# A change to a kernel

A Trainium2 kernel in Tile. Each change is traced through the code before it is run; then its result is given, and at the end why.

## The inputs

From the reference program:

~~~python
D_MODEL = 1024
BATCH = 1
SEQ = 512
DEPTH = 2
HEAD_DIM = 64
ATTN_SCALE = HEAD_DIM ** -0.5
ROPE_THETA = 10000.0
Q_BLOCK = 128
NEG_INF = -1e30
NORM_EPS = 1e-6
A_HEADS = D_MODEL // (4 * HEAD_DIM)
A_KV_HEADS = max(1, A_HEADS // 2)
A_WINDOW = 128
B_HEADS = D_MODEL // (4 * HEAD_DIM)
B_KV_HEADS = 1
CMP_STRIDE = 16
CMP_LEN = 2 * CMP_STRIDE
CMP_HIDDEN = 4 * HEAD_DIM
SLC_LEN = 64
SLC_TOPK = 16
NSA_WINDOW = 512
SLC_FORCED_SCORE = 1e9
C_HEAD_DIM = 128
C_HEADS = D_MODEL // (2 * C_HEAD_DIM)
CONV_WIDTH = 4
GDN_CHUNK = 64
D_FF_RAW = -(-8 * D_MODEL // 3)
D_FF = -(-D_FF_RAW // 256) * 256
A_Q = A_HEADS * HEAD_DIM
A_KV = A_KV_HEADS * HEAD_DIM
B_Q = B_HEADS * HEAD_DIM
B_KV = B_KV_HEADS * HEAD_DIM
B_GATES = 3 * B_HEADS
C_QK = C_HEADS * C_HEAD_DIM
MIX_WIDTH = A_Q + B_Q + C_QK
IN_SPLITS = (A_Q, A_KV, A_KV, B_Q, B_KV, B_KV, B_KV, B_KV, B_KV, B_KV, B_GATES, 3 * C_QK, C_QK, C_HEADS, C_HEADS)
IN_WIDTH = sum(IN_SPLITS)
_drawn_inputs = setup_inputs
def setup_inputs(seed: int = 0) -> dict:
    key = jax.random.key(seed)
    ks = jax.random.split(key, 24)
    f32 = jnp.float32
    L, D = DEPTH, D_MODEL
    cmp_in = CMP_LEN * HEAD_DIM
    def nrm(k, shape, scale):
        return jax.random.normal(k, shape, f32) * scale
    dt = jnp.exp(jax.random.uniform(ks[16], (L, C_HEADS), f32, math.log(1e-3), math.log(1e-1)))
    return {
        'x': nrm(ks[0], (BATCH, SEQ, D), 1.0),
        'c': nrm(ks[1], (BATCH, D), 1.0),
        'norm_mix': 1.0 + nrm(ks[2], (L, D), 0.1),
        'norm_ffn': 1.0 + nrm(ks[3], (L, D), 0.1),
        'ada_w': nrm(ks[4], (L, D, 6 * D), 0.5 * D ** -0.5),
        'ada_b': nrm(ks[5], (L, 6 * D), 0.01),
        'w_in': nrm(ks[6], (L, D, IN_WIDTH), D ** -0.5),
        'attn_sinks': nrm(ks[7], (L, A_HEADS), 1.0),
        'cmp_k_w1': nrm(ks[8], (L, cmp_in, CMP_HIDDEN), cmp_in ** -0.5),
        'cmp_k_w2': nrm(ks[9], (L, CMP_HIDDEN, HEAD_DIM), CMP_HIDDEN ** -0.5),
        'cmp_v_w1': nrm(ks[10], (L, cmp_in, CMP_HIDDEN), cmp_in ** -0.5),
        'cmp_v_w2': nrm(ks[11], (L, CMP_HIDDEN, HEAD_DIM), CMP_HIDDEN ** -0.5),
        'cmp_pe_k': nrm(ks[12], (L, CMP_LEN, HEAD_DIM), 0.1),
        'cmp_pe_v': nrm(ks[13], (L, CMP_LEN, HEAD_DIM), 0.1),
        'gdn_conv_w': nrm(ks[14], (L, CONV_WIDTH, 3 * C_QK), CONV_WIDTH ** -0.5),
        'gdn_A_log': jnp.log(jax.random.uniform(ks[15], (L, C_HEADS), f32, 1.0, 16.0)),
        'gdn_dt_bias': dt + jnp.log(-jnp.expm1(-dt)),
        'gdn_norm': 1.0 + nrm(ks[17], (L, C_HEAD_DIM), 0.1),
        'w_out': nrm(ks[18], (L, MIX_WIDTH, D), MIX_WIDTH ** -0.5),
        'w_gate_up': nrm(ks[19], (L, D, 2 * D_FF), D ** -0.5),
        'w_down': nrm(ks[20], (L, D_FF, D), D_FF ** -0.5),
        'final_norm': 1.0 + nrm(ks[21], (D,), 0.1),
    }
def setup_inputs(seed=0):
    import zlib
    import numpy as np
    out = dict(_drawn_inputs(seed))
    spreads = {}
    factors = {'ada_b': 3.952,
     'attn_sinks': 33.305,
     'cmp_k_w1': 5.295,
     'cmp_k_w2': 5.023,
     'cmp_pe_k': 8.0,
     'cmp_pe_v': 8.0,
     'gdn_A_log': 3.808,
     'gdn_norm': 3.222}
    for name, (base, spread) in spreads.items():
        noise = np.random.default_rng([zlib.crc32(name.encode()), seed]).standard_normal(out[name].shape)
        drawn = base * np.exp(spread * noise) if base else spread * noise
        out[name] = jnp.asarray(drawn.astype(out[name].dtype))
    for name, factor in factors.items():
        out[name] = (out[name] * factor).astype(out[name].dtype)
    return out
~~~

## The kernel

This version passes the check below. Parts that the changes do not touch are left out, as marked.

~~~python
from contextlib import ExitStack
import numpy as np
import concourse.bass as bass
import concourse.tile as tile
from concourse import mybir
F32 = mybir.dt.float32
F32R = mybir.dt.float32r
AF = mybir.ActivationFunctionType
OP = mybir.AluOpType
AX = mybir.AxisListType
PSUM = bass.MemoryType.PSUM
D = 1024
S = 512
DEPTH = 2
NK = 8
NB = 4
NH = 4
HD = 64
CD = 128
D_FF = 2816
NF = D_FF // 128
NCMP = 31
CMPW = 32
EPS = 1e-6
NEG = -1e30
SCALE = HD ** -0.5
AQ, AK, AV, BQ, BKC, BKS, BVS, BKW, BVW, CQKV, CZ, CAB = (
    0, 256, 384, 512, 768, 896, 960, 1024, 1088, 1164, 2700, 3212)
_CONST = {}
def _consts():
# ... lines 31 to 61 left out
    at, cols = {}, 0
    for name, a in parts.items():
        at[name] = (cols, a.shape[1])
        cols += a.shape[1]
    return np.ascontiguousarray(np.concatenate(list(parts.values()), axis=1)), at
CONSTS, CONST_AT = _consts()
def trunk(ctx, tc, I, out, dbg=None):
    nc = tc.nc
    V, A, G, T = nc.vector, nc.scalar, nc.gpsimd, nc.tensor
    dbg = dbg or {}
    cp = ctx.enter_context(tc.tile_pool(name="cp", bufs=1))
    xp = ctx.enter_context(tc.tile_pool(name="xp", bufs=1))
    b8 = ctx.enter_context(tc.tile_pool(name="b8", bufs=1))
    wr = ctx.enter_context(tc.tile_pool(name="wr", bufs=2))
    wp = ctx.enter_context(tc.tile_pool(name="wp", bufs=2))
    c8 = ctx.enter_context(tc.tile_pool(name="c8", bufs=1))
    ab = ctx.enter_context(tc.tile_pool(name="ab", bufs=3))
    s2 = ctx.enter_context(tc.tile_pool(name="s2", bufs=16))
    sm = ctx.enter_context(tc.tile_pool(name="sm", bufs=1))
    ps = ctx.enter_context(tc.tile_pool(name="ps", bufs=3, space=PSUM))
    BANKS = dict(mm=2, gd=2, tp=2, po=2)
    def P(tag, name):
        return ps.tile([128, 512], F32, tag=tag, name=name, bufs=BANKS[tag])
    SLOTS = dict(u=6, g=4, vn=1, ot=1, st=1, pt=2)
    SLOT_OF = dict(ssq="st", vn="vn", ot="ot", st="st", ptt="pt", ee="pt")
    for n in ("gsq", "dt", "td", "pq", "p64", "osq", "kd"):
        SLOT_OF[n] = "g"
    def S2(name, dt=F32):
        tag = SLOT_OF.get(name, "u")
        return s2.tile([128, 512], dt, tag=tag, name=name, bufs=SLOTS[tag])
    def B8(tag, name, shape=(128, 4, 512), dt=F32):
        n = int(np.prod(shape[1:]))
        t = b8.tile([128, 2048], dt, tag=tag, name=name)
        t = t[:, :n]
        if len(shape) == 3:
            t = t.rearrange("p (a b) -> p a b", a=shape[1])
        return t
    def small(name, n, bufs=2):
        return sm.tile([128, n], F32, tag=name, name=name, bufs=bufs)
    def mm(o, l, r, start=True, stop=True):
        return T.matmul(o, l, r, start=start, stop=stop)
    def view4(t):
        return t.rearrange("p (a b) -> p a b", a=4)
    cst = cp.tile([128, CONST_AT["eye16"][0]], F32, name="cst")
    def const(name):
        a, n = CONST_AT[name]
        return cst[:, a:a + n]
    ident = const("ident")
    nv = 113 + 8
    vrow = [S2(f"vrow{l}") for l in range(DEPTH)]
    vcol = [cp.tile([128, nv], F32, name=f"vcol{l}") for l in range(DEPTH)]
    mods = [cp.tile([128, 48], F32, name=f"mods{l}") for l in range(DEPTH)]
    na = [cp.tile([128, 8], F32, name=f"na{i}") for i in range(2 * DEPTH)]
    hsc = cp.tile([128, DEPTH, 12], F32, name="hsc")
    mhalf = cp.tile([128, 16], F32, name="mhalf")
    onesd = cp.tile([128, 2], F32, name="onesd")
    scol = cp.tile([128, 8], F32, name="scol")
    cst_ = [cp.tile([128, 128], F32, name=f"cs{j}") for j in range(2)]
    xws = [cp.tile([128, 2, 4, 32], F32, name=f"xw{j}") for j in range(2)]
    kc = cp.tile([128, 64], F32, name="kc")
    vcb = cp.tile([128, 2, 128], F32, name="vcb")
    for t in cst_ + xws + [kc, vcb]:
        G.memset(t, 0.0)
    def rows(ap, n):
        return ap.rearrange("(r c) -> r c", c=128)[:n]
    nc.sync.dma_start(cst[:, 0:128], I["consts"][:, 0:128])
    nc.sync.dma_start(vrow[0][113:121, :128], rows(I["c"][0], 8))
    def load_vrows(l):
        v = vrow[l]
        nc.sync.dma_start(v[0:8, :128], rows(I["norm_mix"][l], 8))
        nc.sync.dma_start(v[8:16, :128], rows(I["norm_ffn"][l], 8))
        nc.sync.dma_start(v[16:64, :128], rows(I["ada_b"][l], 48))
        nc.sync.dma_start(v[64:112, :128], I["gdn_conv_w"][l].rearrange("w (r c) -> (w r) c", c=128))
        nc.sync.dma_start(v[112:113, :128], rows(I["gdn_norm"][l], 1))
    load_vrows(0)
    xin = [B8(f"q{2 + j}", f"xin{j}", (128, 2, 1024)) for j in range(2)]
    for j in range(2):
        nc.sync.dma_start(xin[j], I["x"][0, 256 * j:256 * j + 256].rearrange("(b p) c -> p b c", p=128))
    V.memset(mhalf, -0.5)
    V.memset(onesd, 1.0 / D)
    def turn_vrows(l, n):
        p = P("tp", "pv")
        T.transpose(p[:, :n], vrow[l][0:n, :128], ident[0:n, 0:n])
        V.tensor_copy(vcol[l][:, :n], p[:, :n])
    turn_vrows(0, 121)
    A.activation(scol, vcol[0][:, 113:121], AF.Silu)
    def ada_raw():
        return wr.tile([128, 4, 512], F32, tag="wraw", name="araw")
    def ada_raw2():
        return ab.tile([128, 2, 512], F32, tag="ab", name="araw2")
    def ada(l, m, halves=(0, 1), tile_=ada_raw, eng=G):
        for half in halves:
            c0 = m * D + half * 512
            c = m * 8 + half * 4
            k = 0
            acc = None
            while k < NK:
                raw = tile_()
                nk = raw.shape[1]
                nc.sync.dma_start(raw, I["ada_w"][l, k * 128:(k + nk) * 128, c0:c0 + 512]
                                  .rearrange("(k p) c -> p k c", p=128))
                for kk in range(nk):
                    t = raw[:, kk]
                    if tile_ is ada_raw:
                        if k == 0:
                            acc = S2("acc")
                        o = acc
                    else:
                        o = t
                    if eng is V and k:
                        V.scalar_tensor_tensor(o, t, scol[:, k:k + 1], acc, op0=OP.mult, op1=OP.add)
                    elif eng is V:
                        V.tensor_scalar(o, t, scol[:, 0:1], None, op0=OP.mult)
                    elif k:
                        A.activation(t, t, AF.Copy, scale=scol[:, k:k + 1])
                        G.tensor_tensor(o, t, acc, op=OP.add)
                    else:
                        A.activation(o, t, AF.Copy, scale=scol[:, 0:1])
                    acc = o
                    k += 1
                yield
            p = P("tp", "pada")
            for j in range(4):
                T.transpose(p[:, j * 128:j * 128 + 128], acc[:, j * 128:j * 128 + 128], ident)
            V.tensor_reduce(mods[l][:, c:c + 4], view4(p), axis=AX.X, op=OP.add)
            V.tensor_add(mods[l][:, c:c + 4], mods[l][:, c:c + 4], vcol[l][:, 16 + c:20 + c])
            if m in (1, 4):
                i = 2 * l + (m == 4)
                g = (0 if m == 1 else 8) + half * 4
                V.scalar_tensor_tensor(na[i][:, half * 4:half * 4 + 4], mods[l][:, c:c + 4], 1.0, vcol[l][:, g:g + 4],
                                       op0=OP.add, op1=OP.mult)
    def run(g):
        for _ in g:
            pass
    HALF = (slice(0, 256), slice(256, 512))
    class Norm:
        def __init__(self, a, b, tags):
            self.a, self.b, self.tags = a, b, tags
            self.pre, self.ssq = None, S2("ssq")
        def add(self, k, sl=slice(0, 512), eng=V):
            if k == 0:
                A.activation(self.ssq[:, sl], xt[k][:, sl], AF.Square)
                return
            sq = S2("sq")
            A.activation(sq[:, sl], xt[k][:, sl], AF.Square)
            eng.tensor_tensor(self.ssq[:, sl], self.ssq[:, sl], sq[:, sl], op=OP.add)
        def stat(self, i):
            p = P("tp", "pstat")
            for b in range(2):
                mm(p[:, b:b + 1], self.ssq[:, i * 256 + b * 128:i * 256 + b * 128 + 128], onesd[:, 0:1])
            ms = small("ms", 2)
            V.tensor_scalar(ms, p[:, 0:2], EPS, None, op0=OP.add)
            rs = small("rs", 2)
            G.tensor_tensor(rs, ms, mhalf[:, 0:2], op=OP.pow)
            pb = P("po", "pbc")[:, 0:256]
            for b in range(2):
                mm(pb[:, b * 128:b * 128 + 128], rs[:, b:b + 1].to_broadcast([128, 128]), ident)
            return pb
# ... lines 220 to 236 left out
        def parts(self):
            return tuple([self.h[2 * (k // 4) + n][:, k % 4] for k in range(NK)] for n in (0, 1))
    MIX, FFN = ("h0", "h1", "q2", "q3"), ("h0", "h1", "h2", "h3")
    class Last:
        def add(self, k, sl, eng):
            pass
    def norm_mix(l):
        return Norm(na[2 * l], mods[l][:, 0:8], MIX)
    def norm_ffn(l):
        return Norm(na[2 * l + 1], mods[l][:, 24:32], FFN)
    xt = [xp.tile([128, 512], F32, name=f"x{k}") for k in range(NK)]
# ... lines 248 to 252 left out
    first = iter([(b8, t) for t in ("h0", "h1", "q0", "q1")] + [(c8, t) for t in ("ck", "cq", "cv", "cz")])
    def first_raw():
        pool, tag = next(first)
        return pool.tile([128, 4, 512], F32, tag=tag, name="araw")
    def vt_weights(l):
# ... lines 258 to 260 left out
        for k0, nk in ((0, 3), (3, 3), (6, 2)):
            raw = ab.tile([128, 1024], F32, tag="ab", name="rawt")[:, :nk * 276].rearrange("p (k c) -> p k c", k=nk)
# ... lines 263 to 285 left out
    def raw_piece(w, r0, nk, c0, n):
        raw = wr.tile([128, 2048], F32, tag="wraw", name="wraw")
        v = raw[:, :nk * n].rearrange("p (k c) -> p k c", k=nk)
        nc.sync.dma_start(v, w[r0:r0 + 128 * nk, c0:c0 + n].rearrange("(k p) c -> p k c", p=128))
        return v
    def split(src, to=None):
        nk, n = src.shape[1], src.shape[2]
        if to is not None:
            hi, lo = to
        else:
            hi, lo = (wp.tile([128, 1024], F32R, tag=t, name=t)[:, :nk * n].rearrange("p (k c) -> p k c", k=nk)
                      for t in ("whi", "wlo"))
        A.activation(hi, src, AF.Copy)
        V.tensor_tensor(lo, src, hi.bitcast(F32), op=OP.subtract)
        return hi, lo
    def product(p, w, r, c0=0, sl=slice(0, 512)):
        (wh, wl), (rh, rl) = w, r
        n = len(rh)
        for k in range(n):
            a, b = wh[:, k, c0:c0 + 128], wl[:, k, c0:c0 + 128]
            mm(p[:, sl], a, rh[k][:, sl], start=(k == 0), stop=False)
            mm(p[:, sl], a, rl[k][:, sl], start=False, stop=False)
            mm(p[:, sl], b, rh[k][:, sl], start=False, stop=(k == n - 1))
    def update(m, p, g, norm_, sl=slice(0, 512)):
        V.scalar_tensor_tensor(xt[m][:, sl], p[:, sl], g, xt[m][:, sl], op0=OP.mult, op1=OP.add)
        if norm_ is not None:
            norm_.add(m, sl, G if m < NK - 1 else V)
    def late():
        nc.sync.dma_start(cst[:, 128:], I["consts"][:, 128:CONST_AT["eye16"][0]])
        for l in range(DEPTH):
            for n, name in enumerate(("attn_sinks", "gdn_A_log", "gdn_dt_bias")):
                src = I[name]
                nc.sync.dma_start(hsc[:, l, 4 * n:4 * n + 4], bass.AP(
                    tensor=src.tensor, offset=src.offset + 4 * l, ap=[[0, 128], [1, 4]]))
        load_vrows(1)
        turn_vrows(1, 113)
    def halves(ms, tile_, then, n):
        for m in ms:
            tile_(0, m)
        after = then(0)
        for j, m in enumerate(ms):
            tile_(1, m)
            for _ in range(n if j else 1):
                next(after, None)
        run(after)
        run(then(1))
    def resident(i, k, n):
        t = c8.tile([128, 2, k, n], F32R, tag=("ck", "cq", "cv", "cz")[i], name="wres")
        return t[:, 0], t[:, 1]
    def layer(l, side, norm, vt):
        w_in = I["w_in"][l]
        vc, md = vcol[l], mods[l]
        def feed(n=2):
            for _ in range(n):
                next(side, None)
# ... lines 341 to 345 left out
        vtok = c8.tile([128, NB, 256], F32, tag="vtok", name="vtok")
# ... lines 347 to 364 left out
        A.activation(e, e, AF.Exp, scale=-1.0)
        z = small("spz", 16, 1)
        V.tensor_scalar(z, e, 2.0, None, op0=OP.add)
# ... lines 368 to 375 left out
        V.scalar_tensor_tensor(q, q, 1.0, z, op0=OP.add, op1=OP.mult)
        V.tensor_scalar(xa, xa, 0.0, None, op0=OP.max)
        V.scalar_tensor_tensor(xa, q, 2.0, xa, op0=OP.mult, op1=OP.add)
# ... lines 379 to 387 left out
        A.activation(eg, p[:, 0:48], AF.Exp)
        nca = small("nca", 16, 1)
        V.tensor_scalar(nca, p[:, 48:64], -1.0, None, op0=OP.mult)
        egc, esuf, eglast = eg[:, 0:16], eg[:, 16:32], eg[:, 32:48]
        ckv = {n: c8.tile([128, NH, S], F32, tag=n, name=n) for n in ("ck", "cq", "cv", "cz")}
        def conv(p, n, hd):
            ti = {"cq": 0, "ck": 4, "cv": 8}[n] + hd
            cw = [vc[:, 64 + 12 * w + ti:65 + 12 * w + ti] for w in range(4)]
            acc = S2("cacc")
            A.activation(acc, p, AF.Identity, scale=cw[3])
            for s in (1, 2, 3):
                V.scalar_tensor_tensor(acc[:, s:], p[:, :S - s], cw[3 - s], acc[:, s:], op0=OP.mult, op1=OP.add)
            if n != "cv":
                A.activation(ckv[n][:, hd], acc, AF.Silu)
                return
            A.activation(acc, acc, AF.Silu)
            p = P("gd", "pt")
            for c in range(NB):
                T.transpose(p[:, c * 128:c * 128 + 128], acc[:, c * 128:c * 128 + 128], ident)
            V.tensor_tensor(ckv[n][:, :, hd * 128:hd * 128 + 128], view4(p),
                            beta[:, :, hd:hd + 1].to_broadcast([128, 4, 128]), op=OP.mult)
        def pair(c0, then, first=None):
            raw = raw_piece(w_in, 0, NK, c0, 256) if first is None else first
            for j in range(2):
                w = split(raw[:, :, j * 128:j * 128 + 128])
                p = P("mm" if first is None else "gd", "pj")
                for sl in (slice(0, 512),) if first is None else HALF:
                    product(p, w, h, 0, sl)
                then(p, j)
                feed()
        def convs(n, off):
            for j in range(2):
                pair(CQKV + off + 256 * j, lambda p, i: conv(p, n, 2 * j + i), ck_raw if (n, j) == ("ck", 0) else None)
        convs("ck", 512)
        convs("cq", 0)
        ck, cq, cv, cz = ckv["ck"], ckv["cq"], ckv["cv"], ckv["cz"]
        ss = small("ss", 32, 1)
        def turn(src, c):
            p = P("gd", "pt")
            for hd in range(NH):
                T.transpose(p[:, hd * 128:hd * 128 + 128], src[:, hd, c * 128:c * 128 + 128], ident)
            return p
        def sumsq(p, dst, junk):
            A.activation(junk, p, AF.Square)
            V.tensor_reduce(dst, view4(junk), axis=AX.X, op=OP.add)
        for c in range(NB):
            p = turn(ck, c)
            j = S2("gsq")
            sumsq(p, ss[:, 4 * c:4 * c + 4], j)
            p = turn(cq, c)
            j = S2("gsq")
            sumsq(p, ss[:, 16 + 4 * c:20 + 4 * c], j)
        rr = small("rr", 32, 1)
        V.tensor_scalar(ss, ss, EPS, None, op0=OP.add)
        G.tensor_tensor(rr[:, 0:16], ss[:, 0:16], mhalf, op=OP.pow)
        G.tensor_tensor(rr[:, 16:32], ss[:, 16:32], mhalf, op=OP.pow)
        rk = rr[:, 0:16]
        cols = small("gcols", 80, 1)
        bneg, scn, kdc, rqs, qsc = (cols[:, 16 * n:16 * n + 16] for n in range(5))
        beta16 = small("beta16", 16, 1)
        V.tensor_copy(beta16.rearrange("p (b c) -> p b c", b=4), beta)
        V.scalar_tensor_tensor(bneg, rk, -1.0, beta16, op0=OP.mult, op1=OP.mult)
# ... lines 450 to 453 left out
        at = B8("q1", "at", (128, 16, 128))
        qk = B8("h2", "qk", (128, 16, 128))
        for c in range(NB):
# ... lines 457 to 462 left out
            V.tensor_tensor(view4(dt_), view4(p), const("mband")[:, 0:128].unsqueeze(1).to_broadcast([128, 4, 128]), op=OP.add)
            for hd in range(NH):
                i = 4 * c + hd
                d = dt_[:, hd * 128:hd * 128 + 128]
                A.activation(d, d, AF.Exp, bias=nca[:, i:i + 1])
            p = P("po", "pbr")
            for hd in range(NH):
                i = 4 * c + hd
                mm(p[:, hd * 128:hd * 128 + 128], bneg[:, i:i + 1].to_broadcast([128, 128]), ident)
            ee = S2("ee")
            V.tensor_tensor(ee, p, dt_, op=OP.mult)
            G.tensor_tensor(view4(dt_), view4(dt_), ident.unsqueeze(1).to_broadcast([128, 4, 128]), op=OP.add)
            for src, dst, f in ((ck, at, ee), (cq, qk, dt_)):
                p = P("gd", "pkk")
                for hd in range(NH):
                    mm(p[:, hd * 128:hd * 128 + 128], ck[:, hd, cs], src[:, hd, cs])
                for hd in range(NH):
                    i = 4 * c + hd
                    V.scalar_tensor_tensor(dst[:, i], p[:, hd * 128:hd * 128 + 128], rk[:, i:i + 1],
                                           f[:, hd * 128:hd * 128 + 128], op0=OP.mult, op1=OP.mult)
        convs("cv", 1024)
        for j in range(2):
            pair(CZ + 256 * j, lambda p, i, j=j: A.activation(cz[:, 2 * j + i], p, AF.Silu))
        lane = B8("q0", "lane", (128, 2048))
        al = lane[:, 0:512].rearrange("p (i j) -> p i j", i=16)
        a16 = lane[:, 512:768].rearrange("p (i j) -> p i j", i=16)
        xl = lane[:, 768:1024].rearrange("p (i c) -> p i c", i=16)
        pr = lane[:, 1024:1280].rearrange("p (i c) -> p i c", i=16)
        x2 = lane[:, 1280:1792].rearrange("p (x i c) -> p x i c", x=2, i=16)
        up = B8("h3", "up", (128, 16, 128))
        G.memset(up, 0.0)
        for r in range(4):
            s = slice(32 * r, 32 * r + 32)
            V.transpose(al[s].rearrange("p i (h m) -> p i h m", h=2), at[s, :, s].rearrange("p m (h i) -> p i h m", h=2))
        nc.sync.dma_start(lane[:, 768:1024], I["consts"][:, CONST_AT["eye16"][0]:])
# ... lines 498 to 500 left out
        for j in range(15):
            n = 15 - j
            G.tensor_tensor(pr[:, :n], a16[:, j + 1:, j:j + 1].to_broadcast([128, n, 16]),
                            xl[:, j:j + 1].to_broadcast([128, n, 16]), op=OP.mult)
            G.tensor_tensor(xl[:, j + 1:], xl[:, j + 1:], pr[:, :n], op=OP.add)
        for n, m_ in enumerate((m0, m1)):
# ... lines 507 to 525 left out
        V.tensor_tensor(td, p16, d16, op=OP.add)
# ... lines 527 to 563 left out
        och, ocl = B8("q0", "och", dt=F32R), B8("q1", "ocl", dt=F32R)
        st = None
        for c in range(NB):
            cs = slice(c * 128, c * 128 + 128)
            hs = [slice(hd * 128, hd * 128 + 128) for hd in range(NH)]
            r_ = cv[:, c]
            if c < NB - 1:
                p = turn(ck, c)
                kd = S2("kd")
                V.tensor_tensor(view4(kd), view4(p), kdc[:, 4 * c:4 * c + 4].unsqueeze(2).to_broadcast([128, 4, 128]),
                                op=OP.mult)
            if c:
                p = P("gd", "pks")
                for hd in range(NH):
                    mm(p[:, hs[hd]], ck[:, hd, cs], st[:, hs[hd]])
                for hd in range(NH):
                    i = 4 * c + hd
                    V.scalar_tensor_tensor(r_[:, hs[hd]], p[:, hs[hd]], scn[:, i:i + 1], r_[:, hs[hd]],
                                           op0=OP.mult, op1=OP.add)
            p = P("gd", "pvn")
            for hd in range(NH):
                mm(p[:, hs[hd]], up[:, 4 * c + hd], r_[:, hs[hd]])
            vn = S2("vn")
            A.activation(vn, p, AF.Copy)
            ot = S2("ot")
            if c:
                p = P("gd", "pqs")
                for hd in range(NH):
                    mm(p[:, hs[hd]], cq[:, hd, cs], st[:, hs[hd]])
                for hd in range(NH):
                    i = 4 * c + hd
                    A.activation(ot[:, hs[hd]], p[:, hs[hd]], AF.Identity, scale=qsc[:, i:i + 1])
            if c < NB - 1:
                p = P("gd", "psu")
                for hd in range(NH):
                    mm(p[:, hs[hd]], kd[:, hs[hd]], vn[:, hs[hd]])
                if c == 0:
                    st = S2("st")
                    V.tensor_copy(st, p)
                else:
                    for hd in range(NH):
                        i = 4 * c + hd
                        V.scalar_tensor_tensor(st[:, hs[hd]], st[:, hs[hd]], eglast[:, i:i + 1], p[:, hs[hd]],
                                               op0=OP.mult, op1=OP.add)
            p = P("gd", "pin")
            for hd in range(NH):
                mm(p[:, hs[hd]], qk[:, 4 * c + hd], vn[:, hs[hd]])
            for hd in range(NH):
                i = 4 * c + hd
                if c:
                    V.scalar_tensor_tensor(ot[:, hs[hd]], p[:, hs[hd]], rqs[:, i:i + 1], ot[:, hs[hd]],
                                           op0=OP.mult, op1=OP.add)
                else:
                    A.activation(ot[:, hs[hd]], p[:, hs[hd]], AF.Identity, scale=rqs[:, i:i + 1])
            j = S2("osq")
            so = small("so", 4)
            sumsq(ot, so, j)
            V.tensor_scalar(so, so, 1.0 / CD, EPS, op0=OP.mult, op1=OP.add)
            ro = small("ro", 4)
            G.tensor_tensor(ro, so, mhalf[:, 0:4], op=OP.pow)
            G.tensor_tensor(view4(ot), view4(ot), ro.unsqueeze(2).to_broadcast([128, 4, 128]), op=OP.mult)
            p = P("gd", "pot")
            for hd in range(NH):
                T.transpose(p[:, hs[hd]], ot[:, hs[hd]], ident)
            V.scalar_tensor_tensor(view4(j), view4(p), vc[:, 112:113], cz[:, :, cs], op0=OP.mult, op1=OP.mult)
            A.activation(och[:, :, cs], view4(j), AF.Copy)
            V.tensor_tensor(ocl[:, :, cs], view4(j), och[:, :, cs].bitcast(F32), op=OP.subtract)
        def rope(p, dst):
            w = S2("sw")
            for r in range(4):
                A.activation(w[32 * r:32 * r + 32], p[32 * (r ^ 1):32 * (r ^ 1) + 32], AF.Copy)
            V.tensor_tensor(dst, p, const("cos"), op=OP.mult)
            G.tensor_tensor(w, w, const("sin"), op=OP.mult)
            V.tensor_add(dst, dst, w)
        def stack_q(src, half, dst):
            a, b = (slice(0, 64), slice(64, 128)) if half == 0 else (slice(64, 128), slice(0, 64))
            A.activation(dst[a], src[a], AF.Copy)
            V.tensor_tensor(dst[b], src[a], dst[a].bitcast(F32), op=OP.subtract)
        def stack_k(src, half, hi, lo):
            a = slice(64 * half, 64 * half + 64)
            for b in (slice(0, 64), slice(64, 128)):
                A.activation(hi[b], src[a], AF.Copy)
            for b in (slice(0, 64), slice(64, 128)):
                V.tensor_tensor(lo[b], src[a], hi[a].bitcast(F32), op=OP.subtract)
        aq, bq, bqr = (ab.tile([128, 2, 512], F32, tag="ab", name=n) for n in ("aq", "bq", "bqr"))
        kvx = c8.tile([128, 2, 512], F32, tag="kvx", name="kvx")
        ksw = c8.tile([128, 512], F32, tag="ksw", name="ksw")
        akd = ab.tile([128, 2, 512], F32, tag="ab4", name="akd", bufs=1)
        def single(view, then):
            w = split(view)
            p = P("mm", "pj")
            product(p, w, h)
            then(p)
        def shifted(p):
            for j in range(2):
                src = p[64 * j:64 * j + 64]
                A.activation(kvx[0:64, j], src, AF.Copy)
                A.activation(kvx[64:128, j, 0:S - 1], src[:, 1:S], AF.Copy)
        def both(p, j):
            A.activation(bq[:, j], p, AF.Copy)
            rope(p, bqr[:, j])
        def rope_k(p):
            t = S2("kr")
            rope(p, t)
            for j in range(2):
                for b in range(2):
                    A.activation(akd[64 * b:64 * b + 64, j], t[64 * j:64 * j + 64], AF.Copy)
# ... lines 671 to 677 left out
        w2 = c8.tile([128, 2, 3, 64], F32, tag="w2", name="w2")
# ... lines 679 to 681 left out
        def squeeze(piece):
            raw = wr.tile([128, 2, 4, 256], F32, tag="wraw", name="craw")
# ... lines 684 to 697 left out
        raw2 = wr.tile([128, 2048], F32, tag="wraw", name="wraw")[:, :1024].rearrange("p (k c) -> p k c", k=8)
# ... lines 699 to 704 left out
        def rope_q(p, j):
            rope(p, aq[:, j])
            squeeze(2 + j)
# ... lines 708 to 722 left out
        for hd in range(NH):
            for j in range(2):
                mm(p[32 * hd:32 * hd + NCMP, 0:64], hct[:, j, 32:32 + NCMP], w2[:, j, 2], start=(j == 0), stop=(j == 1))
        for hd in range(NH):
# ... lines 727 to 729 left out
        def weights_t(pts, nkb):
            p, t = P("tp", "ppt"), S2("ptt")
            res = []
            for pt in pts:
                o = len(res) * nkb
                for kb in range(nkb):
                    T.transpose(p[:, (o + kb) * 128:(o + kb) * 128 + 128], pt[:, kb * 128:kb * 128 + 128], ident)
                res.append(t[:, o * 128:(o + nkb) * 128])
            n = len(pts) * nkb * 128
            A.activation(t[:, :n], p[:, :n], AF.Copy)
            return res
        def attend(score, order, qb, k0, mask, wgt, sink=None):
            n = (qb + 1 - k0) * 128
            mx, lsum = small("mx", 4, 4), small("lsum", 4, 4)
            pts = [None] * NH
            pack = 512 // n
            for i, hd in enumerate(order):
                if i % pack == 0:
                    pb, tb = P("mm", "psc"), S2("sc")
                p, t = (x[:, i % pack * n:i % pack * n + n] for x in (pb, tb))
                score(p, hd, slice(qb * 128, qb * 128 + 128), slice(k0 * 128, k0 * 128 + n))
                V.tensor_tensor_reduce(t, p, mask[:, mask.shape[1] - n:], 1.0, -3e38, OP.add, OP.max, mx[:, hd:hd + 1])
                pts[hd] = t
            nm = small("nm", 4, 4)
            if sink is not None:
                V.scalar_tensor_tensor(mx, sink, 1.0 / SCALE, mx, op0=OP.mult, op1=OP.max)
            V.tensor_scalar(nm, mx, -SCALE, None, op0=OP.mult)
            for hd in range(NH):
                A.activation(pts[hd], pts[hd], AF.Exp, bias=nm[:, hd:hd + 1], scale=SCALE,
                             accum_out=lsum[:, hd:hd + 1])
            if sink is not None:
                es = small("es", 4, 4)
                V.tensor_add(es, sink, nm)
                A.activation(es, es, AF.Exp)
                V.tensor_add(lsum, lsum, es)
            V.reciprocal(lsum, lsum)
            if wgt is not None:
                V.tensor_mul(lsum, lsum, wgt)
            for hd in range(NH):
                (V, G)[hd % 2].tensor_scalar(pts[hd], pts[hd], lsum[:, hd:hd + 1], None, op0=OP.mult)
            return pts
        def emit_o(po, j0, qb):
            v = po[:, 0:256].rearrange("p (a b) -> p a b", a=2)
            o = (slice(None), slice(j0, j0 + 2), slice(qb * 128, qb * 128 + 128))
            A.activation(abh[o], v, AF.Copy)
            V.tensor_tensor(abl[o], v, abh[o].bitcast(F32), op=OP.subtract)
        def mix_values(po, pts, nkb, val, start, stop):
            for j2 in range(2):
                two = pts[2 * j2:2 * j2 + 2]
                pt = weights_t(two, nkb) if nkb <= 2 else weights_t(two[:1], nkb) + weights_t(two[1:], nkb)
                for j in range(nkb):
                    for i in range(2):
                        mm(po[64 * i:64 * i + 64, 128 * j2:128 * j2 + 128], val(j, 2 * j2 + i),
                           pt[i][:, j * 128:j * 128 + 128],
                           start=(start and j2 == 0 and j == 0), stop=(stop and j2 == 1 and j == nkb - 1))
        bqs, bks, abh, abl = (B8(t, n, dt=F32R) for t, n in zip(MIX, ("bqs", "bks", "abh", "abl")))
        sink = hsc[:, l, 0:4]
        def score_a(p, hd, qs, ks):
            b = slice(64 * (hd % 2), 64 * (hd % 2) + 64)
            mm(p, aq[b, hd // 2, qs], akd[b, hd // 2, ks])
        for qb in range(NB):
            k0 = max(qb - 1, 0)
            pts = attend(score_a, (0, 2, 1, 3), qb, k0, const("mband"), None, sink)
            po = P("po", "poa")
            mix_values(po, pts, qb + 1 - k0, lambda j, hd: vtok[:, k0 + j, 64 * (hd // 2):64 * (hd // 2) + 64], True, True)
            emit_o(po, 0, qb)
        for hd in range(NH):
            stack_q(bqr[:, hd // 2], hd % 2, bqs[:, hd])
        for j in range(2):
            stack_k(ksw, j, bks[:, 2 * j], bks[:, 2 * j + 1])
        cm = const("cmask").rearrange("p (b n) -> p b n", b=NB)
        cvd = const("cvalid").rearrange("p (b n) -> p b n", b=NB)
        for qb in range(NB):
            qs_ = slice(qb * 128, qb * 128 + 128)
            pcs = P("mm", "pcs")
            for j in range(2):
                mm(pcs[:, 64 * j:64 * j + 64], bq[:, j, qs_], kc)
            t = cst_[qb % 2]
            t4 = t[:, 0:128].rearrange("p (a b) -> p a b", a=4)[:, :, 0:NCMP]
            V.tensor_tensor(t4, pcs[:, 0:128].rearrange("p (a b) -> p a b", a=4)[:, :, 0:NCMP],
                            cm[:, qb].unsqueeze(1).to_broadcast([128, 4, NCMP]), op=OP.add)
            mx, lsum = small("mx", 4, 4), small("lsum", 4, 4)
            V.tensor_reduce(mx, t4, axis=AX.X, op=OP.max)
            nm = small("nm", 4, 4)
            V.tensor_scalar(nm, mx, -SCALE, None, op0=OP.mult)
            for hd in range(NH):
                A.activation(t4[:, hd], t4[:, hd], AF.Exp, bias=nm[:, hd:hd + 1], scale=SCALE)
            V.tensor_tensor(t4, t4, cvd[:, qb].unsqueeze(1).to_broadcast([128, 4, NCMP]), op=OP.mult)
            V.tensor_reduce(lsum, t4, axis=AX.X, op=OP.add)
            V.tensor_scalar(lsum, lsum, 1e-30, None, op0=OP.max)
            V.reciprocal(lsum, lsum)
            V.tensor_mul(lsum, lsum, sg[:, qb, 0:4])
            V.tensor_tensor(t4, t4, lsum.unsqueeze(2).to_broadcast([128, 4, NCMP]), op=OP.mult)
            ptc, = weights_t([t], 1)
            po = P("po", "pob")
            for j in range(2):
                mm(po[:, 128 * j:128 * j + 128], vcb[:, j], ptc[:, 0:128], start=(j == 0), stop=False)
            for br in range(2):
                def score_b(p, hd, qs, ks):
                    mm(p, bqs[:, hd, qs], bks[:, 2 * br, ks], stop=False)
                    mm(p, bqs[:, hd, qs], bks[:, 2 * br + 1, ks], start=False)
                pts = attend(score_b, (0, 1, 2, 3), qb, 0, const("mfull"), sg[:, qb, 4 + 4 * br:8 + 4 * br])
                mix_values(po, pts, qb + 1, lambda j, hd: vtok[:, j, 128 + 64 * br:192 + 64 * br], False, br == 1)
            emit_o(po, 2, qb)
        oh = [abh[:, j] for j in range(4)] + [och[:, j] for j in range(4)]
        ol = [abl[:, j] for j in range(4)] + [ocl[:, j] for j in range(4)]
        norm = norm_ffn(l)
        for piece in range(2):
            raw = raw_piece(I["w_out"][l], 0, NK, 256 * piece, 256)
            for j in range(2):
                m = 2 * piece + j
                p = P(("mm", "gd")[j], "pw")
                product(p, split(raw[:, :, j * 128:j * 128 + 128]), (oh, ol))
                update(m, p, md[:, 16 + m:17 + m], norm)
        w = []
        for piece in range(2, 4):
            raw = raw_piece(I["w_out"][l], 0, NK, 256 * piece, 256)
            for j in range(2):
                w.append(split(raw[:, :, j * 128:j * 128 + 128], resident(len(w), 8, 128)))
        def last_tiles(i, m):
            p = P(("mm", "gd")[m % 2], "pw")
            product(p, w[m - 4], (oh, ol), 0, HALF[i])
            update(m, p, md[:, 16 + m:17 + m], norm, HALF[i])
        halves(range(4, NK), last_tiles, norm.finish, 3)
        return norm
    def ffn(l, side, norm, following, then):
# ... lines 856 to 858 left out
        def spare(n):
            return [ab.tile([128, 8, 128], F32R, tag="ab4" if n and q else "ab", bufs=1 if n and q else 3, name="wsp")
                    for q in range(2)]
        for g in range(6):
            f0, nt = max(4 * g - 2, 0), 4 if g else 2
            hh, hl = (B8(f"q{(g + 1) % 2 * 2 + j}", n, dt=F32R) for j, n in ((0, "fh"), (1, "fl")))
            for t0 in range(0, nt, 2):
                rg = raw_piece(wg, 0, NK, (f0 + t0) * 128, 256)
                ru = raw_piece(wg, 0, NK, D_FF + (f0 + t0) * 128, 256)
                for jobs in ((0, 1),) if f0 + t0 == 0 else ((0,), (1,)):
                    ws = {}
                    for j in jobs:
                        to = j and len(jobs) == 2
                        ws[j] = [split(q[:, :, j * 128:j * 128 + 128], spare(n) if to else None)
                                 for n, q in enumerate((rg, ru))]
                    for sl in HALF if len(jobs) == 2 else (slice(0, 512),):
                        for j in jobs:
                            t = t0 + j
                            pg, pu = P("mm", "pg"), P("gd", "pu")
                            product(pg, ws[j][0], h, 0, sl)
                            product(pu, ws[j][1], h, 0, sl)
                            s = S2("sil")[:, sl]
                            A.activation(s, pg[:, sl], AF.Silu)
                            V.tensor_tensor(s, s, pu[:, sl], op=OP.mult)
                            A.activation(hh[:, t, sl], s, AF.Copy)
                            V.tensor_tensor(hl[:, t, sl], s, hh[:, t, sl].bitcast(F32), op=OP.subtract)
                    for _ in range(2):
                        next(side, None)
            r = ([hh[:, t] for t in range(nt)], [hl[:, t] for t in range(nt)])
            if f0 + nt < NF:
                for c0 in range(0, D, 512):
                    raw = raw_piece(wd, f0 * 128, nt, c0, 512)
                    for c1 in range(0, 512, 256):
                        w = split(raw[:, :, c1:c1 + 256])
                        for c2 in (0, 128):
                            m = (c0 + c1 + c2) // 128
                            p = P("tp" if c2 else "po", "pd")
                            product(p, w, r, c2)
                            update(m, p, md[:, 40 + m:41 + m], None)
                    next(side, None)
                continue
            run(side)
            norm = following()
            w = []
            for c0 in range(0, D, 512):
                raw = raw_piece(wd, f0 * 128, nt, c0, 512)
                for c1 in range(0, 512, 256):
                    w.append(split(raw[:, :, c1:c1 + 256], resident(len(w), 4, 256)))
            def last_tiles(i, m):
                p = P(("po", "tp", "mm", "gd")[m % 4], "pd")
                product(p, w[m // 2], r, m % 2 * 128, HALF[i])
                update(m, p, md[:, 40 + m:41 + m], norm, HALF[i])
            halves(range(NK), last_tiles, lambda i: then(norm, i), 2)
        return norm
    def chain(*gens):
        for g in gens:
            yield from g
    def last(norm, i):
        if i == 0:
            fn = norm.fn = ab.tile([128, 1024], F32, tag="ab", name="fn")
# ... lines 919 to 921 left out
        for b in range(2 * i, 2 * i + 2):
            yield
            p2 = [P("mm", "pf"), P("gd", "pf")]
            for k in range(NK):
                T.transpose(p2[k // 4][:, 128 * (k % 4):128 * (k % 4) + 128], xt[k][:, b * 128:b * 128 + 128], ident)
            s = small("fs", 2)
            j = S2("fsq")
            for n in range(2):
                A.activation(j, p2[n], AF.Square, accum_out=s[:, n:n + 1])
            r = small("fr", 1)
            V.tensor_add(r, s[:, 0:1], s[:, 1:2])
            V.tensor_scalar(r, r, 1.0 / D, EPS, op0=OP.mult, op1=OP.add)
            G.tensor_tensor(r, r, mhalf[:, 0:1], op=OP.pow)
            o = ab.tile([128, 1024], F32, tag="ab", name="of")
            for n in range(2):
                V.scalar_tensor_tensor(o[:, 512 * n:512 * n + 512], p2[n], r[:, 0:1], fn[:, 512 * n:512 * n + 512],
                                       op0=OP.mult, op1=OP.mult)
            nc.sync.dma_start(out[0, b * 128:b * 128 + 128], o)
    for l in range(DEPTH):
        side = chain(*[ada(0, m, tile_=ada_raw2) for m in ((2, 4, 3, 5) if l == 0 else ())])
        norm = layer(l, side, norm, None if l else vt)
        run(side)
        if l < DEPTH - 1:
            side = chain(*[ada(n, m, tile_=ada_raw2) for n, m in ((1, 1), (1, 0), (1, 2), (1, 3), (1, 4), (1, 5))])
            norm = ffn(l, side, norm, lambda: norm_mix(l + 1), Norm.finish)
            run(side)
        else:
            ffn(l, iter(()), norm, Last, last)
_INS = ["x", "c", "norm_mix", "norm_ffn", "ada_w", "ada_b", "w_in", "attn_sinks", "cmp_k_w1", "cmp_k_w2", "cmp_v_w1",
        "cmp_v_w2", "cmp_pe_k", "cmp_pe_v", "gdn_conv_w", "gdn_A_log", "gdn_dt_bias", "gdn_norm", "w_out",
        "w_gate_up", "w_down", "final_norm"]
def kernel(**inputs):
    import concourse.bacc as bacc
    from concourse.bass_utils import run_bass_kernel_spmd
    nc = bacc.Bacc("TRN2", target_bir_lowering=False, num_devices=1, dynamic_dma_scratch_size=1024)
    arrays, aps = {}, {}
    for name in _INS:
        a = np.ascontiguousarray(inputs[name])
        arrays[f"in_{name}_dram"] = a
        aps[name] = nc.dram_tensor(f"in_{name}_dram", a.shape, mybir.dt.from_np(a.dtype), kind="ExternalInput").ap()
    arrays["consts_dram"] = CONSTS
    aps["consts"] = nc.dram_tensor("consts_dram", CONSTS.shape, F32, kind="ExternalInput").ap()
    out = nc.dram_tensor("out_0_dram", (1, S, D), F32, kind="ExternalOutput").ap()
# ... lines 965 to 969 left out
~~~

## The check

Each version is built for the chip and then run in the instruction-level simulator with its race detector on. The run must end, and the outputs must be finite and agree with the reference within bounds. A version can fail by a data race, a semaphore race, a deadlock, NaN or inf, wrong values, a read of memory that it has not written, or a refusal by the build. The simulator fills memory that was never written with NaN and refuses most reads of bytes that still belong to an earlier tile. Tile gives a tile its slot at its first write; tiles of one tag take their slots in the order in which the code first writes them, while other ready work may be reordered; a deadlock over slots is found when the kernel is built. The race detector takes semaphore waits and drains, with what follows from them, as order. Queue order serves between TensorE's matmuls and transposes, except in the row-tile case below; on another engine it does not order a compute instruction's write after an earlier compute instruction's read, whatever the distance. It also counts as data races, when nothing orders them, two engines on one PSUM bank and 32-partition quadrant, reads included; two matmuls from different row tiles of one tiling mode into one bank and quadrant; and two Pool instructions in which different Q7 cores both read or both write the same 16 partitions, the cores being counted from each operand's start partition. A wait on an engine's compute instruction covers its earlier compute instructions. Most reads of SBUF or PSUM bytes last written under another tensor's name are refused, padding included.

## Change 1, to the kernel above

~~~diff
--- before.py
+++ after.py
@@ -82,8 +82,8 @@
     BANKS = dict(mm=2, gd=2, tp=2, po=2)
     def P(tag, name):
         return ps.tile([128, 512], F32, tag=tag, name=name, bufs=BANKS[tag])
-    SLOTS = dict(u=6, g=4, vn=1, ot=1, st=1, pt=2)
-    SLOT_OF = dict(ssq="st", vn="vn", ot="ot", st="st", ptt="pt", ee="pt")
+    SLOTS = dict(u=6, g=4, vn=1, st=1, pt=2)
+    SLOT_OF = dict(ssq="st", vn="vn", st="st", ptt="pt", ee="pt")
     for n in ("gsq", "dt", "td", "pq", "p64", "osq", "kd"):
         SLOT_OF[n] = "g"
     def S2(name, dt=F32):
@@ -406,7 +406,7 @@
                 T.transpose(p[:, c * 128:c * 128 + 128], acc[:, c * 128:c * 128 + 128], ident)
             V.tensor_tensor(ckv[n][:, :, hd * 128:hd * 128 + 128], view4(p),
                             beta[:, :, hd:hd + 1].to_broadcast([128, 4, 128]), op=OP.mult)
-        def pair(c0, then, first=None):
+        def pair_(c0, then, first=None):
             raw = raw_piece(w_in, 0, NK, c0, 256) if first is None else first
             for j in range(2):
                 w = split(raw[:, :, j * 128:j * 128 + 128])
@@ -415,6 +415,9 @@
                     product(p, w, h, 0, sl)
                 then(p, j)
                 feed()
+                yield
+        def pair(*args):
+            run(pair_(*args))
         def convs(n, off):
             for j in range(2):
                 pair(CQKV + off + 256 * j, lambda p, i: conv(p, n, 2 * j + i), ck_raw if (n, j) == ("ck", 0) else None)
@@ -428,7 +431,7 @@
                 T.transpose(p[:, hd * 128:hd * 128 + 128], src[:, hd, c * 128:c * 128 + 128], ident)
             return p
         def sumsq(p, dst, junk):
-            A.activation(junk, p, AF.Square)
+            A.activation(junk if len(p.shape) == 2 else view4(junk), p, AF.Square)
             V.tensor_reduce(dst, view4(junk), axis=AX.X, op=OP.add)
         for c in range(NB):
             p = turn(ck, c)
@@ -481,8 +484,6 @@
                     V.scalar_tensor_tensor(dst[:, i], p[:, hd * 128:hd * 128 + 128], rk[:, i:i + 1],
                                            f[:, hd * 128:hd * 128 + 128], op0=OP.mult, op1=OP.mult)
         convs("cv", 1024)
-        for j in range(2):
-            pair(CZ + 256 * j, lambda p, i, j=j: A.activation(cz[:, 2 * j + i], p, AF.Silu))
         lane = B8("q0", "lane", (128, 2048))
         al = lane[:, 0:512].rearrange("p (i j) -> p i j", i=16)
         a16 = lane[:, 512:768].rearrange("p (i j) -> p i j", i=16)
@@ -585,14 +586,14 @@
                 mm(p[:, hs[hd]], up[:, 4 * c + hd], r_[:, hs[hd]])
             vn = S2("vn")
             A.activation(vn, p, AF.Copy)
-            ot = S2("ot")
+            ot = cq[:, :, cs]
             if c:
                 p = P("gd", "pqs")
                 for hd in range(NH):
                     mm(p[:, hs[hd]], cq[:, hd, cs], st[:, hs[hd]])
                 for hd in range(NH):
                     i = 4 * c + hd
-                    A.activation(ot[:, hs[hd]], p[:, hs[hd]], AF.Identity, scale=qsc[:, i:i + 1])
+                    A.activation(ot[:, hd], p[:, hs[hd]], AF.Identity, scale=qsc[:, i:i + 1])
             if c < NB - 1:
                 p = P("gd", "psu")
                 for hd in range(NH):
@@ -611,23 +612,10 @@
             for hd in range(NH):
                 i = 4 * c + hd
                 if c:
-                    V.scalar_tensor_tensor(ot[:, hs[hd]], p[:, hs[hd]], rqs[:, i:i + 1], ot[:, hs[hd]],
+                    V.scalar_tensor_tensor(ot[:, hd], p[:, hs[hd]], rqs[:, i:i + 1], ot[:, hd],
                                            op0=OP.mult, op1=OP.add)
                 else:
-                    A.activation(ot[:, hs[hd]], p[:, hs[hd]], AF.Identity, scale=rqs[:, i:i + 1])
-            j = S2("osq")
-            so = small("so", 4)
-            sumsq(ot, so, j)
-            V.tensor_scalar(so, so, 1.0 / CD, EPS, op0=OP.mult, op1=OP.add)
-            ro = small("ro", 4)
-            G.tensor_tensor(ro, so, mhalf[:, 0:4], op=OP.pow)
-            G.tensor_tensor(view4(ot), view4(ot), ro.unsqueeze(2).to_broadcast([128, 4, 128]), op=OP.mult)
-            p = P("gd", "pot")
-            for hd in range(NH):
-                T.transpose(p[:, hs[hd]], ot[:, hs[hd]], ident)
-            V.scalar_tensor_tensor(view4(j), view4(p), vc[:, 112:113], cz[:, :, cs], op0=OP.mult, op1=OP.mult)
-            A.activation(och[:, :, cs], view4(j), AF.Copy)
-            V.tensor_tensor(ocl[:, :, cs], view4(j), och[:, :, cs].bitcast(F32), op=OP.subtract)
+                    A.activation(ot[:, hd], p[:, hs[hd]], AF.Identity, scale=rqs[:, i:i + 1])
         def rope(p, dst):
             w = S2("sw")
             for r in range(4):
@@ -768,9 +756,9 @@
             for hd in range(NH):
                 (V, G)[hd % 2].tensor_scalar(pts[hd], pts[hd], lsum[:, hd:hd + 1], None, op0=OP.mult)
             return pts
-        def emit_o(po, j0, qb):
+        def emit_o(po, qb):
             v = po[:, 0:256].rearrange("p (a b) -> p a b", a=2)
-            o = (slice(None), slice(j0, j0 + 2), slice(qb * 128, qb * 128 + 128))
+            o = (slice(None), slice(2, 4), slice(qb * 128, qb * 128 + 128))
             A.activation(abh[o], v, AF.Copy)
             V.tensor_tensor(abl[o], v, abh[o].bitcast(F32), op=OP.subtract)
         def mix_values(po, pts, nkb, val, start, stop):
@@ -782,17 +770,43 @@
                         mm(po[64 * i:64 * i + 64, 128 * j2:128 * j2 + 128], val(j, 2 * j2 + i),
                            pt[i][:, j * 128:j * 128 + 128],
                            start=(start and j2 == 0 and j == 0), stop=(stop and j2 == 1 and j == nkb - 1))
-        bqs, bks, abh, abl = (B8(t, n, dt=F32R) for t, n in zip(MIX, ("bqs", "bks", "abh", "abl")))
         sink = hsc[:, l, 0:4]
         def score_a(p, hd, qs, ks):
             b = slice(64 * (hd % 2), 64 * (hd % 2) + 64)
             mm(p, aq[b, hd // 2, qs], akd[b, hd // 2, ks])
+        def cz_pairs():
+            for j in range(2):
+                yield from pair_(CZ + 256 * j, lambda p, i: A.activation(cz[:, 2 * j + i], p, AF.Silu))
+        cz_tiles = cz_pairs()
         for qb in range(NB):
             k0 = max(qb - 1, 0)
             pts = attend(score_a, (0, 2, 1, 3), qb, k0, const("mband"), None, sink)
             po = P("po", "poa")
             mix_values(po, pts, qb + 1 - k0, lambda j, hd: vtok[:, k0 + j, 64 * (hd // 2):64 * (hd // 2) + 64], True, True)
-            emit_o(po, 0, qb)
+            A.activation(aq[:, :, qb * 128:qb * 128 + 128], po[:, 0:256].rearrange("p (a b) -> p a b", a=2), AF.Copy)
+            for _ in range((1, 2, 1, 0)[qb]):
+                next(cz_tiles, None)
+        def gdn_out(c):
+            cs = slice(c * 128, c * 128 + 128)
+            ot = cq[:, :, cs]
+            j = S2("osq")
+            so = small("so", 4)
+            sumsq(ot, so, j)
+            V.tensor_scalar(so, so, 1.0 / CD, EPS, op0=OP.mult, op1=OP.add)
+            ro = small("ro", 4)
+            G.tensor_tensor(ro, so, mhalf[:, 0:4], op=OP.pow)
+            G.tensor_tensor(ot, ot, ro.unsqueeze(2).to_broadcast([128, 4, 128]), op=OP.mult)
+            p = P("gd", "pot")
+            for hd in range(NH):
+                T.transpose(p[:, hd * 128:hd * 128 + 128], ot[:, hd], ident)
+            V.scalar_tensor_tensor(view4(j), view4(p), vc[:, 112:113], cz[:, :, cs], op0=OP.mult, op1=OP.mult)
+            A.activation(och[:, :, cs], view4(j), AF.Copy)
+            V.tensor_tensor(ocl[:, :, cs], view4(j), och[:, :, cs].bitcast(F32), op=OP.subtract)
+        for c in range(NB):
+            gdn_out(c)
+        bqs, bks, abh, abl = (B8(t, n, dt=F32R) for t, n in zip(MIX, ("bqs", "bks", "abh", "abl")))
+        A.activation(abh[:, 0:2], aq, AF.Copy)
+        V.tensor_tensor(abl[:, 0:2], aq, abh[:, 0:2].bitcast(F32), op=OP.subtract)
         for hd in range(NH):
             stack_q(bqr[:, hd // 2], hd % 2, bqs[:, hd])
         for j in range(2):
@@ -830,7 +844,7 @@
                     mm(p, bqs[:, hd, qs], bks[:, 2 * br + 1, ks], start=False)
                 pts = attend(score_b, (0, 1, 2, 3), qb, 0, const("mfull"), sg[:, qb, 4 + 4 * br:8 + 4 * br])
                 mix_values(po, pts, qb + 1, lambda j, hd: vtok[:, j, 128 + 64 * br:192 + 64 * br], False, br == 1)
-            emit_o(po, 2, qb)
+            emit_o(po, qb)
         oh = [abh[:, j] for j in range(4)] + [och[:, j] for j in range(4)]
         ol = [abl[:, j] for j in range(4)] + [ocl[:, j] for j in range(4)]
         norm = norm_ffn(l)
~~~

### Trace

1. Hunks in order.
- `SLOTS`/`SLOT_OF`: tag `ot` goes, freeing one 2 KiB slot.
- `pair` becomes generator `pair_` (tags `wraw`, `whi`, `wlo`, PSUM `mm`/`gd`), with wrapper `pair(*args)`.
- `sumsq`: the junk output takes a 3-D view for a 3-D input.
- The cz pairs leave their place after `convs("cv")`.
- `ot` becomes `cq[:, :, cs]`, written per head.
- The output norm leaves the chunk loop; it becomes `gdn_out`.
- `emit_o` keeps only planes 2:4.
- `bqs, bks, abh, abl` (tags h0, h1, q2, q3) are created later. Window output goes into `aq`. `cz_pairs` runs between window blocks. `abh`/`abl` planes 0:2 are filled from `aq`.

2. Does `pair(*args)` still fit its callers? The printed call in `convs` passes three positionals, and `run` drains the generator. The four tiles of two calls come out as before. Closed for printed calls.

3. Do all cz tiles get computed? Each `pair_` yields twice, after `then` and `feed`, so two pairs give four yields. The counts `(1, 2, 1, 0)` sum to 4: tile 0 at qb=0, tiles 1 and 2 at qb=1, tile 3 at qb=2. The lambda reads `j` while its pair is still current, so the late binding gives 0,0,1,1. `gdn_out` follows the fourth tile. Closed.

4. Is `h` still present for the late cz products? It sits in tags h0, h1, q2, q3 (`MIX`). The next tiles of these tags, `bqs, bks, abh, abl`, are now created after the window loop, and their first writes follow. `och`/`ocl` use q0/q1, whose earlier tiles `lane` and `at` are older. Closed by the first writes of `bqs`, `bks`, `abh` and `abl`, which follow the cz products.

5. Does writing `ot` into `cq` destroy something needed? Columns `cs` of `cq` are read by the `qk` build, long before, and by `pqs` of the same chunk. The ScalarE write for c>0 reads that `pqs` bank, so it follows the matmuls; at c=0 there is no `pqs`. Chunk c+1 reads other columns. The `V.scalar_tensor_tensor` rewrites `ot[:, hd]`, [128,128], elementwise at equal addresses. Shapes agree: `sumsq` gets [128,4,128] and writes `view4(junk)`; the Pool multiply has [128,4,128] on all three operands, in SBUF. Closed.

6. Window output in `aq`: block qb writes columns qb·128 to qb·128+127, and `score_a` for that block reads only those query columns. Later blocks read other columns. The write depends on `po`, hence on those scores, and Tile tracks the WAR. `abh[:, 0:2]` then reads all 512 columns, all four blocks written. Planes 0:2 and 2:4 together fill `abh`. Legal fp32 to F32R copy. Closed.

7. PSUM: the cz tile takes one `mm` bank (512 fp32, 2 KiB) between `attend` calls, whose `psc` tiles are then already read by later code. Two `wraw` slots hold at most the raw cz piece and the next. Closed.

8. `feed` moved as well. Each tile calls `feed()`, two `next(side)`. For l=0, `side` chains `ada(0, m, tile_=ada_raw2)` for four m. Each m has 2 halves, and each half takes 8/2 = 4 loads, so 8 yields per m and 32 in all. Before the change, ck, cq, cv and cz gave 16 tiles, or 32 nexts: every ada load was issued before `bq`, `bqr` or `aq` was written. Now only 12 tiles precede them, or 24 nexts. Eight loads remain, exactly `ada(0, 5)`.

9. Where do these eight fall? `both(p, j)` and `rope_q(p, j)` have the callback form of `pair`; their calls lie in left-out lines. As pairs they give 4 tiles, 8 nexts. `ada_raw2` draws `ab` tag `"ab"`, 3 slots; `aq, bq, bqr` draw the same tag. A question of slots follows.

10. How many slots does one half of `ada` need? With `ada_raw2`, `o = t`, and `acc = o` is a slice of the last raw tile. The next load must land before `G.tensor_tensor(o, t, acc)` reads the old tile. Thus two tiles are live at each hand-over.

11. Case BQ first. Tile 0 writes `bq` and `bqr`: two slots. The first `next` runs the old half's transposes, freeing its tile, and load 25 takes slot three. Load 26 needs a slot; load 25 is held until the add that needs load 26. `bq` is released after the compressed scores `pcs`, `bqr` after `stack_q`. `aq` is first written later in tag order than load 26, so it waits too. `pcs` lies behind the window `psc` tiles in tag `mm`, which need `aq`. `stack_q` writes `bqs` in h0, free only after the cz products read `h`; these are also behind in `mm`. The circle closes.

12. Case AQ first. `aq` takes one slot and loads 25 to 28 rotate through two. Then `bq` and `bqr` are written once load 28 has been transposed, and all three slots are taken. Load 29 waits for a release, the nearest being `aq` after window attention. Its `pada` bank (tag `tp`) is first written in code at the fifth `next`; with only four nexts in the BQ pair, it falls in the first cz tile's `feed`, before the `ppt` tiles of window block 1. Those wait for `pada` in tag order, `pada` waits for load 29, and `aq` is held by block 1. The same circle.

13. What could break it? Feeds in left-out lines before the `ab` tiles; `def feed(n=2)` has a parameter that no printed call uses. The regions around lines 347, 457 and 527 are unseen, so this stays open. The printed counts, 16 tiles × 2 = 32 yields, match without any extra feed. For l=1, `side` is empty and nothing arises.

14. Weighing: the value paths of steps 3 to 7 close. What remains is the slot circle on tag `"ab"` in layer 0, found at build, certain on every schedule if no unseen feed drains `side` earlier. The forecast is a deadlock over slots. Should it pass, the riskiest new access is the late cz read of `h`, closed by the first writes that follow it in `h`'s tags.

Verdict before the run: it deadlocks (chance of passing: 42 in 100).

### Result

The version deadlocked.

~~~text
DeadlockException: Deadlock detected!
Tile whi_3491 (needed by I-3493, InstActivation from kernel.py::298) is waiting for a slot of tag 'whi' (without tag= or offset=, a tile's tag is its name) of pool 'wp' (bufs=2); all of that tag's slots are held by whi_3425, whi_3456.
Tile araw2_2346 (needed by I-2347, InstDMACopy from kernel.py::161) is waiting for a slot of tag 'ab' of pool 'ab' (bufs=3); all of that tag's slots are held by aq_1971, araw2_2341, bq_1972.
Tile pcs_2937 (needed by I-2938, InstMatmult from kernel.py::102) is waiting for a slot of tag 'mm' of pool 'ps' (bufs=2); all of that tag's slots are held by psc_2853, psc_2895.
Tile sc_2854 (needed by I-2857, InstCustomDveAnt from kernel.py::739) is waiting for a slot of tag 'u' of pool 's2' (bufs=6); all of that tag's slots are held by sc_2488, sc_2494, sc_2604, sc_2610, sc_2688, sc_2694.
Tile wraw_3904 (needed by I-3905, InstDMACopy from kernel.py::289) is waiting for a slot of tag 'wraw' (without tag= or offset=, a tile's tag is its name) of pool 'wr' (bufs=2); all of that tag's slots are held by wraw_3488, wraw_3902.
If the tiles on a line above must be live at the same time, raise bufs= for their tag or give some of them another tag.
  line 979, in kernel: with tile.TileContext(nc, schedule_with_timeline_sim=True) as tc, ExitStack() as ctx:
~~~

## Why change 1 failed

Another version passed the same check. Against the failing version:

~~~diff
--- before.py
+++ after.py
@@ -147,6 +147,9 @@
     A.activation(scol, vcol[0][:, 113:121], AF.Silu)
     def ada_raw():
         return wr.tile([128, 4, 512], F32, tag="wraw", name="araw")
+    def ada_raw3():
+        ada_raw3.n = 1 - getattr(ada_raw3, "n", 1)
+        return B8(f"q{ada_raw3.n}", "araw3")
     def ada_raw2():
         return ab.tile([128, 2, 512], F32, tag="ab", name="araw2")
     def ada(l, m, halves=(0, 1), tile_=ada_raw, eng=G):
@@ -898,6 +901,8 @@
                             V.tensor_tensor(hl[:, t, sl], s, hh[:, t, sl].bitcast(F32), op=OP.subtract)
                     for _ in range(2):
                         next(side, None)
+                    if l == 0 and len(jobs) == 2:
+                        run(ada(0, 5, tile_=ada_raw3))
             r = ([hh[:, t] for t in range(nt)], [hl[:, t] for t in range(nt)])
             if f0 + nt < NF:
                 for c0 in range(0, D, 512):
@@ -952,7 +957,7 @@
                                        op0=OP.mult, op1=OP.mult)
             nc.sync.dma_start(out[0, b * 128:b * 128 + 128], o)
     for l in range(DEPTH):
-        side = chain(*[ada(0, m, tile_=ada_raw2) for m in ((2, 4, 3, 5) if l == 0 else ())])
+        side = chain(*[ada(0, m, tile_=ada_raw2) for m in ((2, 4, 3) if l == 0 else ())])
         norm = layer(l, side, norm, None if l else vt)
         run(side)
         if l < DEPTH - 1:
~~~

Layer 0's `side` holds four `ada` generators of 8 loads each, 32 in all, and each pair tile's `feed()` takes two. The diff moves the four cz tiles behind window block 0, so 12 tiles take 24 loads and those of `ada(0, 5)` run on among `aq, bq, bqr`, which share tag `"ab"` and its 3 slots.

The message then closes a circle. `araw2_2346` waits while `aq_1971`, `araw2_2341` and `bq_1972` hold the slots. The ids fit the first and second loads of one half. Without the second load that half's `pada` is never written, and the `ppt` tiles of window blocks 1 to 3 follow it in tag `tp` (likely: the message prints no `tp` line). So six `sc` tiles, two for each of those blocks, stay held. `sc_2854` waits for them, which keeps `psc_2853` and `psc_2895`, which stop `pcs_2937`, which keeps `bq`. `aq` stays until the window outputs are copied to `abh` and `abl`. The `whi` line is likely w_out work queued behind, and the `wraw` line a first ffn load behind that: `wraw_3902` and `wraw_3904` stand two ids apart, as `rg` and `ru` do.

The rule, slots given at first write and in code order within a tag, comes from the check's text. The repair leaves `(2, 4, 3)` in `side`, 24 loads, and runs `ada(0, 5, tile_=ada_raw3)` in the ffn on q0/q1 while group 0 uses q2/q3. That cures it: its columns, from 40 on, are first used by the ffn's `update`.

On a chip. The build stops while the instructions are being ordered, so no program exists and nothing reaches a chip.

The trace in hindsight. The forecast was right. Steps 8 and 12 decided it: 16 tiles × 2 = 32 against 12 × 2 = 24, and a `pada` standing before block 1's `ppt`. Step 12 is false at "Load 29 waits for a release, the nearest being `aq`": `bqr` frees first, through `stack_q`. The message lists no `bqr`, and `psc_2853` shows `bqs` already written; load 29, likely `araw2_2341`, took a slot and load 30 waited. The result rules out step 11's case, in which `aq` would hold no slot. Steps 9 and 11 to 13 rested on left-out calls; step 13's doubt about unseen feeds is settled, since loads did remain. The trace named no second fault.

To carry over. When pair tiles that drive a side generator through `feed()` are moved later, recount the generator's yields against the calls left, and check which long-lived tiles of its slot tag and which PSUM tag order the remaining loads now meet.
